# A change to a kernel

A Trainium2 kernel in Tile. Each change is traced through the code before it is run; then its result is given, and at the end why.

## The inputs

From the reference program:

~~~python
D_MODEL = 1024
BATCH = 1
SEQ = 512
DEPTH = 2
D_FF = 2816
N_HEADS = 16
N_KV_GROUPS = 2
HEADS_PER_GROUP = N_HEADS // N_KV_GROUPS
HEAD_DIM = 64
CMP_LEN = 32
CMP_STRIDE = 16
CMP_HIDDEN = 256
SEL_LEN = 64
N_SELECT = 16
WINDOW = 512
Q_BLOCK = 128
POOL_WINDOWS = (2, 4, 8, 16)
POOL_GROUP_DIM = 128
POOL_WIDTH = len(POOL_WINDOWS) * POOL_GROUP_DIM
N_BRANCHES = 2
Q_WIDTH = N_HEADS * HEAD_DIM
KV_WIDTH = N_KV_GROUPS * HEAD_DIM
N_NSA_GATES = 3 * N_HEADS
IN_SPLITS = (Q_WIDTH, KV_WIDTH, KV_WIDTH, KV_WIDTH, KV_WIDTH, KV_WIDTH, KV_WIDTH,
             N_NSA_GATES, POOL_WIDTH, N_BRANCHES * D_MODEL)
IN_WIDTH = sum(IN_SPLITS)
RMS_EPS = 1e-6
ALIBI_MAX_BIAS = 8.0
kernel_name = "hybrid_pool_nsa_macaron_gated"
_drawn_inputs = setup_inputs
def setup_inputs(seed: int = 0) -> dict:
    key = jax.random.key(seed)
    ks = jax.random.split(key, 24)
    def dense(k, shape, fan_in):
        return jax.random.normal(k, shape, jnp.float32) * (fan_in ** -0.5)
    def gain(k, shape):
        return 1.0 + 0.01 * jax.random.normal(k, shape, jnp.float32)
    L = DEPTH
    return {
        "x": jax.random.normal(ks[0], (BATCH, SEQ, D_MODEL), jnp.float32),
        "ffn1_norm": gain(ks[1], (L, D_MODEL)),
        "ffn1_w_gate": dense(ks[2], (L, D_MODEL, D_FF), D_MODEL),
        "ffn1_w_up": dense(ks[3], (L, D_MODEL, D_FF), D_MODEL),
        "ffn1_w_down": dense(ks[4], (L, D_FF, D_MODEL), D_FF),
        "mix_norm": gain(ks[5], (L, D_MODEL)),
        "w_in": dense(ks[6], (L, D_MODEL, IN_WIDTH), D_MODEL),
        "cmp_pos": 0.1 * jax.random.normal(ks[7], (L, CMP_LEN, HEAD_DIM), jnp.float32),
        "cmp_k_w1": dense(ks[8], (L, CMP_LEN * HEAD_DIM, CMP_HIDDEN), CMP_LEN * HEAD_DIM),
        "cmp_k_w2": dense(ks[9], (L, CMP_HIDDEN, HEAD_DIM), CMP_HIDDEN),
        "cmp_v_w1": dense(ks[10], (L, CMP_LEN * HEAD_DIM, CMP_HIDDEN), CMP_LEN * HEAD_DIM),
        "cmp_v_w2": dense(ks[11], (L, CMP_HIDDEN, HEAD_DIM), CMP_HIDDEN),
        "pool_w": dense(ks[12], (L, len(POOL_WINDOWS), POOL_GROUP_DIM, POOL_GROUP_DIM), POOL_GROUP_DIM),
        "pool_scale": 1.0 + 0.1 * jax.random.normal(ks[13], (L, POOL_WIDTH), jnp.float32),
        "w_branch_pool": dense(ks[14], (L, POOL_WIDTH, D_MODEL), POOL_WIDTH),
        "w_branch_nsa": dense(ks[15], (L, Q_WIDTH, D_MODEL), Q_WIDTH),
        "w_out": dense(ks[16], (L, D_MODEL, D_MODEL), D_MODEL),
        "ffn2_norm": gain(ks[17], (L, D_MODEL)),
        "ffn2_w_gate": dense(ks[18], (L, D_MODEL, D_FF), D_MODEL),
        "ffn2_w_up": dense(ks[19], (L, D_MODEL, D_FF), D_MODEL),
        "ffn2_w_down": dense(ks[20], (L, D_FF, D_MODEL), D_FF),
        "final_norm": gain(ks[21], (D_MODEL,)),
    }
def setup_inputs(seed=0):
    import zlib
    import numpy as np
    out = dict(_drawn_inputs(seed))
    spreads = {}
    factors = {'ffn1_norm': 8.0,
     'mix_norm': 7.584,
     'cmp_pos': 2.876,
     'ffn2_norm': 8.0,
     'final_norm': 5.479}
    for name, (base, spread) in spreads.items():
        noise = np.random.default_rng([zlib.crc32(name.encode()), seed]).standard_normal(out[name].shape)
        drawn = base * np.exp(spread * noise) if base else spread * noise
        out[name] = __import__('jax').numpy.asarray(drawn.astype(out[name].dtype))
    for name, factor in factors.items():
        out[name] = (out[name] * factor).astype(out[name].dtype)
    return out
~~~

## The kernel

This version passes the check below.

~~~python
from contextlib import ExitStack
import numpy as np
import concourse.bacc as _bacc
import concourse.bass as bass
import concourse.tile as tile
from concourse import mybir
from concourse.bass_utils import run_bass_kernel_spmd
from concourse.masks import make_identity
F32 = mybir.dt.float32
F32R = mybir.dt.float32r
AF = mybir.ActivationFunctionType
ALU = mybir.AluOpType
AX = mybir.AxisListType
P = 128
T = 512
TB = T // P
D = 1024
ND = D // P
DEPTH = 2
NFF = 2816 // P
H = 16
G = 2
DH = 64
NCMP = 31
EPS = 1e-6
MASKED = 1e30
OFF_KC, OFF_KS, OFF_KW, OFF_GATE = 1024, 1280, 1536, 1792
OFF_POOL, OFF_GP, OFF_GA = 1840, 2352, 3376
SLOPES = [float(np.float32(2.0 ** (-(h + 1) / 2))) for h in range(H)]
BANKS = {"mm": 2, "sc": 2, "pt": 3, "pv": 1}
FF_CHUNKS = ((0, 8), (8, 8), (16, 6))
ROWS = {"ffn1_norm": 0, "mix_norm": 16, "ffn2_norm": 32, "final_norm": 48,
        "pool_scale": 56, "cmp_pos": 64}
N_ROWS = 96
def f32(ap):
    return ap.bitcast(F32)
def bc(ap, axis, n):
    return ap.unsqueeze(axis).broadcast_to(
        list(ap.shape[:axis]) + [n] + list(ap.shape[axis:])
    )
class Trunk:
    def __init__(self, ctx, tc, io):
        self.tc, self.nc, self.io = tc, tc.nc, io
        self.dx, self.first = {}, None
        self.sb = ctx.enter_context(tc.tile_pool(name="sb", bufs=1))
        self.ps = ctx.enter_context(
            tc.tile_pool(name="ps", bufs=2, space=bass.MemoryType.PSUM)
        )
        self.dr = ctx.enter_context(
            tc.tile_pool(name="dr", bufs=1, space=bass.MemoryType.DRAM)
        )
    def unit(self, tag, bufs, dt=F32, name=None, shape=(P, T)):
        return self.sb.tile(list(shape), dt, tag=tag, bufs=bufs, name=name or tag)
    def whole(self, shape, name, bufs=1):
        n = int(np.prod(shape[1:]))
        t = self.unit(name, bufs, F32, name, (P, -(-n // 64) * 64))[:, :n]
        return t if len(shape) == 2 else t.rearrange("p (a b) -> p a b", a=shape[1])
    def s(self, name="s"):
        return self.unit("s", 5, F32, name)
    def pr(self, name="pr"):
        return self.unit("pr", 5, F32R, name)
    def big(self, dt, name):
        return self.unit("A", 3, dt, name, (P, 8, T))
    def sm(self, w, name="sm"):
        return self.unit("sm", 12, F32, name, (P, w))
    def bank(self, tag):
        return self.ps.tile([P, T], F32, tag=tag, bufs=BANKS[tag], name="ps_" + tag)
    def load(self, src, kt, cols):
        if self.first is not None:
            v, self.first = self.first, None
            return v
        raw = self.unit("wr", 3, F32, "wr", (P, 2048))
        v = raw[:, : kt * cols].rearrange("p (k c) -> p k c", k=kt)
        self.nc.sync.dma_start(v, src.rearrange("(k p) c -> p k c", p=P))
        return v
    def wsplit(self, v):
        a, b = v.shape[1], v.shape[2]
        out = []
        for nm in ("wh", "wl"):
            t = self.unit("w", 6, F32R, nm, (P, 1024))
            out.append(t[:, : a * b].rearrange("p (a b) -> p a b", a=a))
        hi, lo = out
        self.split(hi, lo, v)
        return hi, lo
    def split(self, hi, lo, src):
        self.nc.scalar.activation(hi, src, AF.Copy)
        self.nc.vector.tensor_sub(lo, src, f32(hi))
    def mm3(self, out, terms, first=True, last=True):
        n = len(terms)
        for i, (lh, ll, rh, rl) in enumerate(terms):
            self.nc.tensor.matmul(out, lh, rh, start=first and i == 0, stop=False)
            self.nc.tensor.matmul(out, lh, rl, start=False, stop=False)
            self.nc.tensor.matmul(out, ll, rh, start=False,
                                  stop=last and i == n - 1)
    def proj(self, tag, w, act):
        out = self.bank(tag)
        hi, lo = w
        self.mm3(
            out,
            [(hi[:, k], lo[:, k], act[k][0], act[k][1]) for k in range(hi.shape[1])],
        )
        return out
    def constants(self):
        nc, io = self.nc, self.io
        const = self.whole
        self.ident = const((P, P), "ident")
        make_identity(nc, self.ident)
        self.ones = const((P, P), "ones")
        nc.vector.memset(self.ones, 1.0)
        small = const((P, 64), "small")
        self.mhalf, self.qcol, self.block = (small[:, a:b] for a, b in ((0, 4), (4, 12), (12, 14)))
        self.ramp = [small[:, a : a + (2 << g)] for g, a in enumerate((16, 18, 22, 30))]
        nc.vector.memset(self.mhalf, -0.5)
        self.cols = const((P, N_ROWS), "cols")
    def load_columns(self, names):
        nc, io = self.nc, self.io
        rows = self.s("rows")[:, :P]
        r0 = min(ROWS[nm] for nm in names)
        n = 0
        for nm in names:
            src = io[nm]
            if nm == "cmp_pos":
                src = src.rearrange("l (a b) c -> (l a) (b c)", b=2)
            elif nm == "final_norm":
                src = src.rearrange("(k c) -> k c", c=P)
            else:
                src = src.rearrange("l (k c) -> (l k) c", c=P)
            r = ROWS[nm] - r0
            n = max(n, r + src.shape[0])
            nc.scalar.dma_start(rows[r : r + src.shape[0]], src)
        pt = self.bank("pv")
        nc.tensor.transpose(pt[:, :n], rows[:n], self.ident[:n, :n])
        nc.vector.tensor_copy(self.cols[:, r0 : r0 + n], pt[:, :n])
    def constants2(self):
        nc = self.nc
        const = self.whole
        self.dist = const((P, T), "dist")
        nc.gpsimd.iota(self.dist, pattern=[[-1, T]], base=384, channel_multiplier=1,
                       allow_small_or_imprecise_dtypes=True)
        nc.gpsimd.affine_select(out=self.dist, in_=self.dist, pattern=[[-1, T]],
                                compare_op=ALU.is_ge, fill=MASKED, base=384,
                                channel_multiplier=1)
        self.distc = const((P, T), "distc")
        for j in range(4):
            sl = self.distc[32 * j : 32 * j + 32]
            nc.gpsimd.iota(sl, pattern=[[1, T]], base=-31, channel_multiplier=-16,
                           allow_small_or_imprecise_dtypes=True)
            nc.gpsimd.affine_select(out=sl, in_=sl, pattern=[[1, T]],
                                    compare_op=ALU.is_ge, fill=MASKED, base=-31,
                                    channel_multiplier=-16)
        for h in range(H):
            e = h % 2
            nc.gpsimd.memset(self.qcol[e * DH : e * DH + DH, h // 2 : h // 2 + 1],
                             -(DH ** -0.5) / SLOPES[h])
        nc.gpsimd.memset(self.block, 0.0)
        for j in range(4):
            nc.gpsimd.memset(self.block[32 * j : 32 * j + 32, j % 2 : j % 2 + 1], 1.0)
        for g in range(4):
            for t in range(2 << g):
                nc.gpsimd.memset(self.ramp[g][:, t : t + 1],
                                 float(np.float32((2 << g) / (t + 1))))
    def gain(self, x, col):
        g = self.cols[:, col : col + 1]
        hi = self.unit("xg", 16, F32R, "xh")
        lo = self.unit("xg", 16, F32R, "xl")
        self.gained = (
            self.nc.scalar.activation(hi, x, AF.Copy, scale=g),
            self.nc.vector.scalar_tensor_tensor(lo, x, g, f32(hi), ALU.mult, ALU.subtract),
        )
        return hi, lo
    def norm_piece(self, d, x, row, split=True):
        nc = self.nc
        if d == 0:
            self.xnext = []
        if split:
            self.xnext.append(self.gain(x, row + d))
        if d == 0:
            self.acc = self.s("acc")
            nc.scalar.activation(self.acc, x, AF.Square)
        else:
            sq = self.s("sq")
            nc.scalar.activation(sq, x, AF.Square)
            nc.vector.tensor_add(self.acc, self.acc, sq)
        if d == ND - 1:
            self.xg, self.inv = self.xnext, None
    def stats(self):
        nc = self.nc
        st = self.bank("pv")
        for tb in range(TB):
            nc.tensor.matmul(st[:, 2 * tb : 2 * tb + 2], self.acc[:, tb * P : tb * P + P],
                             self.ones[:, :2], start=True, stop=True)
        self.inv_rms(st[:, : 2 * TB : 2])
        R = self.inv_rms_rows() if self.xg else None
        self.inv = (self.inv[0], R)
    @property
    def R(self):
        if self.inv is None:
            self.stats()
        return self.inv[1]
    @property
    def rcol(self):
        if self.inv is None:
            self.stats()
        return self.inv[0]
    def inv_rms(self, sums):
        v = self.sm(TB, "v")
        self.nc.vector.tensor_scalar(v, sums, 1.0 / D, EPS, ALU.mult, ALU.add)
        rcol = self.whole((P, TB), "rcol", 2)
        self.nc.gpsimd.tensor_tensor(rcol, v, self.mhalf, op=ALU.pow)
        self.inv = (rcol, None)
    def inv_rms_rows(self):
        nc = self.nc
        dg = self.s("dg").rearrange("p (b c) -> p b c", b=TB)
        nc.vector.tensor_mul(dg, bc(self.ident, 1, TB), bc(self.rcol, 2, P))
        rp = self.bank("pv")
        nc.tensor.matmul(rp, self.ones, dg.rearrange("p b c -> p (b c)"), start=True, stop=True)
        R = self.unit("R", 1, F32, "R")
        nc.vector.tensor_copy(R, rp)
        return R
    def run_steps(self, steps, nxt=0):
        fetches = [i for i, (f, _) in enumerate(steps) if f]
        for i, (_, run) in enumerate(steps):
            while nxt < len(fetches) and (nxt == 0 or fetches[nxt - 1] <= i):
                steps[fetches[nxt]][0]()
                nxt += 1
            run()
    def units(self, src, n, kt, cols, cut, use, rows=False, pre=None):
        steps = []
        per = (kt if rows else cols) // cut
        for b in range(n):
            box = {}
            for u in range(per):
                def fetch(b=b, u=u, box=box):
                    if u == 0:
                        box["raw"] = self.load(src(b), kt, cols)
                    raw, sl = box["raw"], slice(u * cut, u * cut + cut)
                    box[u] = self.wsplit(raw[:, sl] if rows else raw[:, :, sl])
                    if pre:
                        pre(b * per + u)
                def run(b=b, u=u, box=box):
                    use(b * per + u, box.pop(u))
                steps.append((fetch, run))
        return steps
    def ffn(self, wg, wu, wd, on_x):
        nc = self.nc
        steps = []
        for ci, (f0, nf) in enumerate(FF_CHUNKS):
            last = ci == len(FF_CHUNKS) - 1
            st = {"act": []}
            def cols(w, f0=f0):
                return lambda b: w[:, f0 * P + b * 256 : f0 * P + b * 256 + 256]
            def gate(i, w, st=st):
                g = self.proj("sc", w, self.xg)
                z = st[i] = self.s("z")
                nc.vector.tensor_mul(z, g, self.R)
                nc.scalar.activation(z, z, AF.Silu)
            def up(i, w, st=st):
                up = self.proj("pt", w, self.xg)
                if i % 4 == 0:
                    st["t"] = self.big(F32R, "act")
                z, u = st.pop(i), self.s("u")
                nc.vector.tensor_mul(u, up, self.R)
                nc.vector.tensor_mul(u, u, z)
                hi, lo = st["t"][:, i % 4], st["t"][:, 4 + i % 4]
                self.split(hi, lo, u)
                st["act"].append((hi, lo))
            def down(d, w, st=st, last=last):
                o = self.proj("mm", w, st["act"])
                x = self.x[d]
                nc.vector.scalar_tensor_tensor(x, o, 0.5, x, ALU.mult, ALU.add)
                if last:
                    on_x(d, x)
            g = self.units(cols(wg), nf // 2, 8, 256, P, gate)
            u = self.units(cols(wu), nf // 2, 8, 256, P, up)
            for i in range(0, nf, 2):
                steps += g[i : i + 2] + u[i : i + 2]
            steps += self.units(
                lambda b, f0=f0, nf=nf: wd[f0 * P : (f0 + nf) * P, b * 256 : b * 256 + 256],
                4, nf, 256, P, down)
        return steps
    def key_cmp_in(self, j, w):
        p = self.proj("mm", w, self.xg)
        xt = self.unit("pc", 2, F32, "Xc").rearrange("p (g t) -> p g t", g=G)
        for g in range(G):
            for par in range(2):
                rows = slice(g * DH, g * DH + DH)
                self.nc.vector.tensor_mul(xt[par * DH : par * DH + DH, g],
                                          p[rows, par::2], self.R[rows, par::2])
        self.Xc[j] = xt
    def keys(self, br, w):
        nc = self.nc
        p = self.proj("mm", w, self.xg)
        kk = self.s("kk")
        nc.vector.tensor_mul(kk, p, self.R)
        for g in range(G):
            same = slice(g * DH, g * DH + DH)
            other = slice(DH - g * DH, 2 * DH - g * DH)
            src, hi, lo = kk[same], self.KH[g], self.KL[g]
            nc.scalar.activation(hi[same, br], src, AF.Copy)
            nc.vector.tensor_sub(lo[same, br], src, f32(hi[same, br]))
            nc.scalar.activation(hi[other, br], src, AF.Copy)
            nc.vector.tensor_sub(lo[other, br], src, f32(hi[same, br]))
    def values(self, tb):
        nc = self.nc
        p = self.bank("mm")
        blk = slice(tb * P, tb * P + P)
        self.mm3(p[:, :304], [(xh[:, blk], xl[:, blk], self.wvh[:, k, :304],
                               self.wvl[:, k, :304]) for k, (xh, xl) in enumerate(self.xg)])
        pv = p[:, :256].rearrange("p (a c) -> p a c", a=4)
        r = self.rcol[:, tb : tb + 1]
        nc.scalar.activation(self.V[:, tb, :, 0], pv, AF.Copy, scale=r)
        nc.vector.scalar_tensor_tensor(self.V[:, tb, :, 1], pv, r,
                                       f32(self.V[:, tb, :, 0]), ALU.mult, ALU.subtract)
        nc.scalar.activation(self.gates[:, tb], p[:, 256:304], AF.Sigmoid, scale=r)
    def key_value_steps(self, l):
        nc = self.nc
        w_in = self.io["w_in"][l]
        self.Xc = [None, None]
        box = {}
        def fetch_kv(br):
            off = (OFF_KS, OFF_KW)[br]
            if br == 0:
                self.wvh, self.wvl = self.big(F32R, "wvh"), self.big(F32R, "wvl")
            raw = self.load(w_in[:, off : off + 256], 8, 256)
            box[br] = self.wsplit(raw[:, :, :P])
            c = slice(br * P, br * P + P)
            self.split(self.wvh[:, :, c], self.wvl[:, :, c], raw[:, :, P:])
            if br == 1:
                gr = self.s("gr")[:, : 8 * 48].rearrange("p (k c) -> p k c", k=8)
                nc.sync.dma_start(
                    gr, w_in[:, OFF_GATE : OFF_GATE + 48].rearrange("(k p) c -> p k c", p=P))
                self.split(self.wvh[:, :, 256:304], self.wvl[:, :, 256:304], gr)
        def run_kv(br):
            if br == 0:
                self.KH = [self.unit("K", 4, F32R, "KH", (P, 2, T)) for _ in range(G)]
                self.KL = [self.unit("K", 4, F32R, "KL", (P, 2, T)) for _ in range(G)]
            self.keys(br, box.pop(br))
        def run_v(tb):
            if tb == 0:
                self.V = self.unit("V", 1, F32R, "V", (P, TB, 4, 2, DH))
                self.gates = self.unit("gates", 1, F32, "gates", (P, TB, 48))
            self.values(tb)
        steps = self.units(lambda b: w_in[:, OFF_KC : OFF_KC + 256], 1, 8, 256, P, self.key_cmp_in)
        steps += [(lambda br=br: fetch_kv(br), lambda br=br: run_kv(br)) for br in range(2)]
        steps += [(None, lambda tb=tb: run_v(tb)) for tb in range(TB)]
        return steps
    def compress_steps(self, l, which):
        nc, io = self.nc, self.io
        w1 = io[("cmp_k_w1", "cmp_v_w1")[which]][l]
        w2 = io[("cmp_k_w2", "cmp_v_w2")[which]][l]
        pos = self.cols[:, ROWS["cmp_pos"] + 16 * l : ROWS["cmp_pos"] + 16 * l + 16]
        st = {}
        def blocks(i):
            X = self.Xc[which]
            bl = self.s("bl")[:, :256].rearrange("p (k m) -> p k m", k=4)
            nc.vector.memset(bl[:, :, 62:], 0.0)
            b4 = bl[:, :, :62].rearrange("p k (g n) -> p k g n", g=G)
            for g in range(G):
                src = bass.AP(tensor=X.tensor, offset=X[:, g, 4 * i : 4 * i + 1].offset,
                              ap=[list(X.ap[0]), [1, 4], [8, NCMP]])
                nc.vector.tensor_add(b4[:, :, g], src, bc(pos[:, 4 * i : 4 * i + 4], 2, NCMP))
            hl = self.pr("blk").rearrange("p (k r m) -> p k r m", k=4, r=2)
            self.split(hl[:, :, 0], hl[:, :, 1], bl)
            if i == 1:
                st["w2r"] = self.whole((P, 2, DH), "w2r")
                nc.sync.dma_start(st["w2r"], w2.rearrange("(c p) d -> p c d", p=P))
            st[i] = hl.rearrange("p k r m -> p k (r m)")
        def use(i, w):
            if i == 0:
                st["hid"] = self.bank("sc")
            bl = st.pop(i)
            for k in range(4):
                for part in range(2):
                    nc.tensor.matmul(st["hid"][:, :256], bl[:, k], w[part][:, k],
                                     start=i + k + part == 0, stop=i == 3 and k == 3 and part == 1)
        steps = self.units(lambda b: w1[b * 1024 : b * 1024 + 1024], 2, 8, 256, 4, use, rows=True,
                           pre=blocks)
        steps.append((None, lambda: self.compress_out(st["w2r"], st["hid"], which)))
        return steps
    def compress_out(self, w2r, hid, which):
        nc = self.nc
        hs = self.s("hs")[:62, :256]
        nc.scalar.activation(hs, hid[64:126, :256], AF.Copy)
        nc.vector.tensor_add(hs, hid[:62, :256], hs)
        nc.scalar.activation(hs, hs, AF.Gelu_apprx_tanh)
        tp = self.bank("pt")
        for c in range(2):
            nc.tensor.transpose(tp[:, c * 62 : c * 62 + 62], hs[:, c * P : c * P + P],
                                self.ident[:62, :62])
        w2h, w2l = self.pr("w2h"), self.pr("w2l")
        if which == 0:
            hh, hl = self.pr("hh")[:, :124], self.pr("hl")[:, :124]
            self.split(hh, hl, tp[:, :124])
            w2h, w2l = (w[:, :256].rearrange("p (c r d) -> p c r d", c=2, r=2)
                        for w in (w2h, w2l))
            self.split(w2h, w2l, bc(w2r, 2, 2))
            kp = self.bank("pv")
            self.mm3(kp[:, :62], [
                (w2h[:, c].rearrange("p r d -> p (r d)"), w2l[:, c].rearrange("p r d -> p (r d)"),
                 hh[:, c * 62 : c * 62 + 62], hl[:, c * 62 : c * 62 + 62]) for c in range(2)])
            self.Kc = []
            for g in range(G):
                kc = self.unit("Kc", 2, F32R, "Kc", (P, 2, 224))
                nc.gpsimd.memset(f32(kc), 0.0)
                self.split(kc[:, 0, 96:127], kc[:, 1, 96:127], kp[:, g * NCMP : g * NCMP + NCMP])
                self.Kc.append(kc)
            return
        hh, hl = (self.pr(n).rearrange("p (a j n) -> p a j n", a=4, j=4) for n in ("hh", "hl"))
        nc.gpsimd.memset(f32(hh), 0.0)
        nc.gpsimd.memset(f32(hl), 0.0)
        src = bc(tp[:, :124].rearrange("p (a n) -> p a n", a=4), 2, 4)
        for a in range(4):
            self.split(hh[:, a, :, :NCMP], hl[:, a, :, :NCMP], src[:, a])
        w2h, w2l = (w[:, :128].rearrange("p (c d) -> p c d", c=2) for w in (w2h, w2l))
        self.split(w2h, w2l, w2r)
        self.Vc = []
        for g in range(G):
            vp = self.bank("pv")
            self.mm3(vp[:, :DH], [
                (hh[:, 2 * c + g].rearrange("p j n -> p (j n)"),
                 hl[:, 2 * c + g].rearrange("p j n -> p (j n)"), w2h[:, c], w2l[:, c])
                for c in range(2)])
            vm = self.s("vm")[:, :128].rearrange("p (j d) -> p j d", j=2)
            nc.vector.tensor_mul(vm, bc(vp[:, :DH], 1, 2), bc(self.block, 2, DH))
            vc = self.unit("Vc", 2, F32R, "Vc", (P, 2, 2, DH))
            self.split(vc[:, :, 0], vc[:, :, 1], vm)
            self.Vc.append(vc)
    def pool_weights(self, l):
        nc = self.nc
        pw = self.s("pw").rearrange("p (g c) -> p g c", g=4)
        nc.sync.dma_start(pw, self.io["pool_w"][l].rearrange("g c d -> c g d"))
        self.pwh, self.pwl = (self.wvh[:, i : i + 4, 384:] for i in (0, 4))
        self.split(self.pwh, self.pwl, pw)
        self.mixed = self.big(F32R, "mixed")
    def pool_unit(self, l, g, w):
        nc = self.nc
        if g == 0:
            self.pool_weights(l)
        p = self.proj("mm", w, self.xg)
        u = self.s("u")
        nc.vector.tensor_mul(u, p, self.R)
        a = u
        for st in range(g + 1):
            sh = 1 << st
            b = self.s("win")
            nc.vector.tensor_copy(b[:, :sh], a[:, :sh])
            nc.vector.tensor_add(b[:, sh:], a[:, sh:], a[:, : T - sh])
            a = b
        n = 2 << g
        nc.vector.tensor_mul(a[:, :n], a[:, :n], self.ramp[g])
        nc.vector.scalar_tensor_tensor(a, a, 1.0 / n, u, ALU.mult, ALU.subtract)
        dh, dl = self.pr("dh"), self.pr("dl")
        self.split(dh, dl, a)
        self.delta[g] = (dh, dl)
    def pool_mix(self, l, g):
        nc = self.nc
        dh, dl = self.delta.pop(g)
        p = self.bank("mm")
        self.mm3(p, [(self.pwh[:, g], self.pwl[:, g], dh, dl)])
        sc = self.cols[:, ROWS["pool_scale"] + 4 * l + g : ROWS["pool_scale"] + 4 * l + g + 1]
        hi, lo = self.mixed[:, g], self.mixed[:, 4 + g]
        nc.scalar.activation(hi, p, AF.Copy, scale=sc)
        nc.vector.scalar_tensor_tensor(lo, p, sc, f32(hi), ALU.mult, ALU.subtract)
    def query_unit(self, m, w):
        nc = self.nc
        p = self.proj("mm", w, self.xg)
        qn = self.s("qn")
        nc.vector.scalar_tensor_tensor(qn, p, self.qcol[:, m : m + 1], self.R, ALU.mult, ALU.mult)
        for e in range(2):
            q = self.unit("x", 8, F32R, "q")
            me, other = slice(e * DH, e * DH + DH), slice(DH - e * DH, 2 * DH - e * DH)
            nc.scalar.activation(q[me], qn[me], AF.Copy)
            nc.vector.tensor_sub(q[other], qn[me], f32(q[me]))
            self.qs[2 * m + e] = q
    def cmp_probs(self, qd):
        nc = self.nc
        kc = self.Kc[qd // 2]
        sp = self.bank("sc")
        for j in range(4):
            for part in range(2):
                nc.tensor.matmul(sp, kc[:, part, 96 - 32 * j : 224 - 32 * j], self.qs[4 * qd + j],
                                 start=j + part == 0, stop=j == 3 and part == 1)
        st = self.s("st")
        nc.vector.tensor_add(st, sp, self.distc)
        tp = self.bank("pt")
        for qb in range(TB):
            nc.tensor.transpose(tp[:, qb * P : qb * P + P], st[:, qb * P : qb * P + P], self.ident)
        t3 = tp.rearrange("p (a n) -> p a n", n=32)
        m = self.sm(16, "mc")
        nc.vector.tensor_reduce(m, t3, axis=AX.X, op=ALU.min)
        nc.vector.tensor_scalar(m, m, 1e20, None, ALU.min)
        e = self.s("ec")
        e3 = e.rearrange("p (a n) -> p a n", n=32)
        nc.vector.tensor_sub(e3, t3, bc(m, 2, 32))
        for j in range(4):
            ej = e3[:, j::4]
            nc.scalar.activation(ej, ej, AF.Exp, scale=-SLOPES[4 * qd + j])
        c = self.sm(16, "cc")
        nc.vector.tensor_reduce(c, e3, axis=AX.X, op=ALU.add)
        nc.vector.tensor_scalar(c, c, 1e-30, None, ALU.max)
        nc.vector.reciprocal(c, c)
        c3 = c.rearrange("p (b j) -> p b j", j=4)
        nc.vector.tensor_mul(c3, c3, self.gates[:, :, 12 * qd : 12 * qd + 12 : 3])
        nc.gpsimd.tensor_mul(e3, e3, bc(c, 2, 32))
        tp = self.bank("pt")
        for qb in range(TB):
            nc.tensor.transpose(tp[:, qb * P : qb * P + P], e[:, qb * P : qb * P + P], self.ident)
        self.pc[qd] = []
        for e in range(2):
            pc = self.unit("pc", 2, F32R, "pc")
            me, other = slice(e * DH, e * DH + DH), slice(DH - e * DH, 2 * DH - e * DH)
            nc.scalar.activation(pc[me], tp[me], AF.Copy)
            nc.vector.tensor_sub(pc[other], tp[me], f32(pc[me]))
            self.pc[qd].append(pc)
    def head_probs(self, h):
        nc = self.nc
        g, q = h // 8, self.qs.pop(h)
        m, c = self.sm(8, "m"), self.sm(8, "c")
        probs = self.probs[h] = {}
        def slot():
            i = self.tpos % 16
            self.tpos += 1
            return self.tbuf[i // 8][:, i % 8]
        def softmax_num(t, sp, i, nk):
            nc.vector.tensor_tensor_reduce(t, sp, self.dist[:, T - nk :], SLOPES[h], 3e38,
                                           ALU.add, ALU.min, m[:, i : i + 1])
            nc.scalar.activation(t, t, AF.Exp, scale=-1.0, bias=m[:, i : i + 1],
                                 accum_out=c[:, i : i + 1])
        for qb in range(TB):
            nk = P * (qb + 1)
            qq = q[:, qb * P : qb * P + P]
            if qb < 2:
                sp = self.bank("sc")[:, : 2 * nk]
                for i, K in enumerate((self.KH[g], self.KL[g])):
                    nc.tensor.matmul(sp, qq, K[:, :, :nk], start=i == 0, stop=i == 1)
                t2 = slot()[:, : 2 * nk].rearrange("p (r k) -> p r k", r=2)
                s2 = sp.rearrange("p (r k) -> p r k", r=2)
                for br in range(2):
                    softmax_num(t2[:, br], s2[:, br], 2 * qb + br, nk)
                    probs[qb, br] = t2[:, br]
            else:
                for br in range(2):
                    sp = self.bank("sc")[:, :nk]
                    for i, K in enumerate((self.KH[g], self.KL[g])):
                        nc.tensor.matmul(sp, qq, K[:, br, :nk], start=i == 0, stop=i == 1)
                    t = slot()[:, :nk]
                    softmax_num(t, sp, 2 * qb + br, nk)
                    probs[qb, br] = t
            ci = c[:, 2 * qb : 2 * qb + 2]
            nc.vector.reciprocal(ci, ci)
            nc.vector.tensor_mul(ci, ci, self.gates[:, qb, 3 * h + 1 : 3 * h + 3])
            for br in range(2):
                t = probs[qb, br]
                nc.vector.tensor_scalar(t, t, ci[:, br : br + 1], None, ALU.mult)
    def head_out(self, h):
        nc = self.nc
        g, probs = h // 8, self.probs.pop(h)
        ops = []
        for br in range(2):
            for kbs in ((0,), (1,), (2, 3)):
                tp = self.bank("pt")
                w, place = 0, []
                for kb in kbs:
                    place.append((kb, w))
                    for qb in range(kb, TB):
                        nc.tensor.transpose(tp[:, w : w + P],
                                            probs[qb, br][:, kb * P : kb * P + P], self.ident)
                        w += P
                ph, pl = self.pr("ph"), self.pr("pl")
                self.split(ph[:, :w], pl[:, :w], tp[:, :w])
                for kb, w0 in place:
                    n = T - kb * P
                    for pp in (ph, pl):
                        ops.append((self.V[:, kb, 2 * br + g].rearrange("p a d -> p (a d)"),
                                    pp[:, w0 : w0 + n], n))
        ops.append((self.Vc[g][:, h % 2].rearrange("p a d -> p (a d)"),
                    self.pc[h // 4][h % 4 // 2], T))
        out = self.bank("pv")
        for i, (lhsT, rhs, n) in enumerate(ops):
            nc.tensor.matmul(out[:, T - n :], lhsT, rhs, start=i == 0, stop=i == len(ops) - 1)
        tmp = self.s("otmp")
        nc.scalar.activation(tmp[:DH], out[DH:], AF.Copy)
        r = (h % 2) * DH
        nc.vector.tensor_add(self.o[r : r + DH, h // 2], out[:DH], tmp[:DH])
    def mixer(self, l, on_x):
        nc, io = self.nc, self.io
        w_in = io["w_in"][l]
        def scratch(name):
            return self.dr.tile([ND, P, T], F32, tag=f"{name}{l}", name=f"{name}{l}")
        dx, dP, dB, dA = (scratch(n) for n in ("dx", "dP", "dB", "dA"))
        self.dx[l] = dx
        self.qs, self.pc, self.probs, self.delta = {}, {}, {}, {}
        def win(off):
            return lambda b: w_in[:, off + b * 256 : off + b * 256 + 256]
        def gate_to(dst):
            def use(d, w):
                p = self.proj("mm", w, self.xg)
                z = self.s("z")
                nc.vector.tensor_mul(z, p, self.R)
                nc.sync.dma_start(dst[d], z)
            return use
        def branch_pool(i, w):
            mixed = [(self.mixed[:, g], self.mixed[:, 4 + g]) for g in range(4)]
            for j in range(2):
                c = slice(j * P, j * P + P)
                p = self.proj("mm", (w[0][:, :, c], w[1][:, :, c]), mixed)
                z = self.s("bp")
                nc.scalar.activation(z, p, AF.Copy)
                nc.sync.dma_start(dB[2 * i + j], z)
        def pairs(off, use):
            return self.units(win(off), 4, 8, 256, P, use)
        q = pairs(0, self.query_unit)
        gp, ga = pairs(OFF_GP, gate_to(dP)), pairs(OFF_GA, gate_to(dA))
        u = self.units(win(OFF_POOL), 2, 8, 256, P, lambda g, w: self.pool_unit(l, g, w))
        bp = self.units(lambda b: io["w_branch_pool"][l][:, b * T : b * T + T], 2, 4, T, 256,
                        branch_pool)
        steps = self.key_value_steps(l)
        ck, cv = self.compress_steps(l, 0), self.compress_steps(l, 1)
        mix = [(None, lambda g=g: self.pool_mix(l, g)) for g in range(4)]
        steps += [ck[0], u[0], ck[1], u[1], ck[2], mix[0], u[2], ck[3], mix[1], u[3], cv[0],
                  mix[2], q[0], cv[1], ck[4], q[1], mix[3], cv[2], bp[0], cv[3], bp[1], cv[4],
                  bp[2]]
        def start():
            self.tbuf, self.tpos = [self.big(F32, "tbuf") for _ in range(2)], 0
            self.o = self.big(F32, "o")
        steps += [bp[3], (None, start)]
        fill = [gp[0:1] + q[2:3], gp[1:2] + q[3:4], gp[2:3], gp[3:4],
                gp[4:5] + q[4:5], gp[5:6] + q[5:6], gp[6:7], gp[7:8],
                ga[0:1] + q[6:7], ga[1:2] + q[7:8], ga[2:3], ga[3:4],
                ga[4:5], ga[5:6], ga[6:7], ga[7:8]]
        for h in range(H):
            if h % 4 == 0:
                steps.append((None, lambda h=h: self.cmp_probs(h // 4)))
            steps.append((None, lambda h=h: self.head_probs(h)))
            if h:
                steps.append((None, lambda h=h: self.head_out(h - 1)))
            steps += fill[h]
        steps.append((None, lambda: self.head_out(H - 1)))
        oh, merged, streams, nx = [], [], {}, [None] * ND
        box = {}
        def split_out():
            for k in range(ND):
                hi, lo = self.unit("xg", 16, F32R, "oh"), self.unit("xg", 16, F32R, "ol")
                self.split(hi, lo, self.o[:, k])
                oh.append((hi, lo))
            box["mh"], box["ml"] = self.big(F32R, "mh"), self.big(F32R, "ml")
        steps.append((None, split_out))
        def pre_nsa(d):
            tiles = [self.s("sA")] + [self.unit("pr", 5, F32, n) for n in ("sP", "bP")]
            for t, src in zip(tiles, (dA, dP, dB)):
                nc.sync.dma_start(t, src[d])
            for t in tiles[:2]:
                nc.scalar.activation(t, t, AF.Sigmoid)
            nc.gpsimd.tensor_mul(tiles[2], tiles[2], tiles[1])
            streams[d] = tiles
        def pre_nsa2(d):
            for i in ((0, 1) if d == 0 else (d + 1,)):
                if i < ND:
                    pre_nsa(i)
        def branch_nsa(d, w):
            p = self.proj("mm", w, oh)
            sA, _, mP = streams.pop(d)
            nc.vector.tensor_mul(sA, p, sA)
            nc.vector.tensor_add(sA, sA, mP)
            hi, lo = box["mh"][:, d], box["ml"][:, d]
            self.split(hi, lo, sA)
            merged.append((hi, lo))
        def pre_out(d):
            nx[d] = self.unit("x", 8, F32, "x")
            nc.sync.dma_start(nx[d], dx[d])
        def out(d, w):
            p = self.proj("mm", w, merged)
            nc.vector.tensor_add(nx[d], p, nx[d])
            on_x(d, nx[d])
            if d == ND - 1:
                self.x = nx
        def cols(name):
            return lambda b: io[name][l][:, b * 256 : b * 256 + 256]
        steps += self.units(cols("w_branch_nsa"), 4, 8, 256, P, branch_nsa, pre=pre_nsa2)
        steps += self.units(cols("w_out"), 4, 8, 256, P, out, pre=pre_out)
        return steps
    def run(self):
        nc, io = self.nc, self.io
        xin = self.big(F32, "xin").rearrange("p k t -> p (k t)").rearrange(
            "p (b c) -> p b c", b=TB)
        self.constants()
        self.load_columns(["ffn1_norm"])
        steps = self.steps()
        for i in range(4):
            nc.sync.dma_start(
                xin[:, :, i * 256 : i * 256 + 256],
                io["x"][0, :, i * 256 : i * 256 + 256].rearrange("(b p) c -> p b c", p=P),
            )
        self.first = self.unit("wr", 3, F32, "wr", (P, 2048)).rearrange("p (k c) -> p k c", k=8)
        for c in (slice(0, P), slice(P, 2 * P)):
            nc.sync.dma_start(self.first[:, :, c],
                              io["ffn1_w_gate"][0][:, c].rearrange("(k p) c -> p k c", p=P))
        self.x, self.xg = [self.unit("x", 8, F32, "x") for _ in range(ND)], []
        tps = []
        for d in range(ND):
            tp = self.bank(("mm", "sc", "pt", "mm", "sc", "pt", "pt", "pv")[d])
            for tb in range(TB):
                nc.tensor.transpose(tp[:, tb * P : tb * P + P],
                                    xin[:, tb, d * P : d * P + P], self.ident)
            self.xg.append(self.gain(tp, ROWS["ffn1_norm"] + d))
            tps.append(tp)
            if d == 5:
                with self.tc.issue_after(self.gained[0].ins), \
                        self.tc.issue_after(self.gained[1].ins):
                    steps[0][0]()
                    nc.vector.tensor_copy(self.x[1], tps[1])
        ms = self.sm(TB, "ms")
        sq = self.big(F32, "sq").rearrange("p k t -> p (k t)")[:, :D]
        with self.tc.issue_after(self.gained[0].ins), self.tc.issue_after(self.gained[1].ins):
            for d in (4, 0, 2, 7, 3, 5, 6):
                if d in (4, 7):
                    nc.scalar.activation(self.x[d], tps[d], AF.Copy)
                else:
                    nc.vector.tensor_copy(self.x[d], tps[d])
            steps[1][0]()
            for tb in range(TB):
                nc.scalar.activation(sq, xin[:, tb], AF.Square, accum_out=ms[:, tb : tb + 1])
            steps[2][0]()
        self.inv_rms(ms)
        self.inv = (self.inv[0], self.inv_rms_rows())
        self.load_columns(["mix_norm", "ffn2_norm", "final_norm", "pool_scale", "cmp_pos"])
        self.constants2()
        self.run_steps(steps, 3)
        self.stats()
        for d in range(ND):
            g = ROWS["final_norm"] + d
            nc.vector.tensor_scalar(self.x[d], self.x[d], self.cols[:, g : g + 1], None, ALU.mult)
        ot = [self.big(F32, "ot").rearrange("p k t -> p (k t)") for _ in range(2)]
        for tb in range(TB):
            row = ot[tb // 2][:, (tb % 2) * D : (tb % 2) * D + D]
            r = self.rcol[:, tb : tb + 1]
            for i in range(2):
                tp = self.bank(("mm", "sc", "pt", "mm", "sc", "pt", "pt", "mm")[2 * tb + i])
                for j in range(4):
                    nc.tensor.transpose(tp[:, j * P : j * P + P],
                                        self.x[4 * i + j][:, tb * P : tb * P + P], self.ident)
                dst = row[:, i * T : i * T + T]
                if i == 0:
                    nc.scalar.activation(dst, tp, AF.Copy, scale=r)
                else:
                    nc.vector.tensor_scalar(dst, tp, r, None, ALU.mult)
                nc.sync.dma_start(io["out"][0, tb * P : tb * P + P, i * T : i * T + T], dst)
    def steps(self):
        io = self.io
        steps = []
        for l in range(DEPTH):
            final = l == DEPTH - 1
            def to_mix(d, x, l=l):
                self.norm_piece(d, x, ROWS["mix_norm"] + 8 * l)
                self.nc.sync.dma_start(self.dx[l][d], x)
            def to_ffn2(d, x, l=l):
                self.norm_piece(d, x, ROWS["ffn2_norm"] + 8 * l)
            def to_next(d, x, l=l, final=final):
                self.norm_piece(d, x, ROWS["ffn1_norm"] + 8 * (l + 1), split=not final)
            f1, f2 = ([io[f"{n}_w_{m}"][l] for m in ("gate", "up", "down")]
                      for n in ("ffn1", "ffn2"))
            steps += self.ffn(*f1, to_mix) + self.mixer(l, to_ffn2) + self.ffn(*f2, to_next)
        return steps
def trunk(tc, io):
    with ExitStack() as ctx:
        Trunk(ctx, tc, io).run()
def kernel(**inputs):
    arrays = {n: np.ascontiguousarray(a) for n, a in inputs.items()}
    nc = _bacc.Bacc("TRN2", target_bir_lowering=False, num_devices=1)
    io = {
        n: nc.dram_tensor(f"in_{n}_dram", a.shape, mybir.dt.from_np(a.dtype),
                          kind="ExternalInput").ap()
        for n, a in arrays.items()
    }
    io["out"] = nc.dram_tensor("out_0_dram", arrays["x"].shape,
                               mybir.dt.from_np(arrays["x"].dtype), kind="ExternalOutput").ap()
    with tile.TileContext(nc) as tc:
        trunk(tc, io)
    r = run_bass_kernel_spmd(nc, [{f"in_{n}_dram": a for n, a in arrays.items()}], core_ids=[0])
    return r.results[0]["out_0_dram"]
~~~

## The check

Each version is built for the chip and then run in the instruction-level simulator with its race detector on. The run must end, and the outputs must be finite and agree with the reference within bounds. A version can fail by a data race, a semaphore race, a deadlock, NaN or inf, wrong values, a read of memory that it has not written, or a refusal by the build. The simulator fills memory that was never written with NaN and refuses most reads of bytes that still belong to an earlier tile. Tile gives a tile its slot at its first write; tiles of one tag take their slots in the order in which the code first writes them, while other ready work may be reordered; a deadlock over slots is found when the kernel is built.

## Change 1, to the kernel above

~~~diff
--- before.py
+++ after.py
@@ -83,8 +83,9 @@
         self.split(hi, lo, v)
         return hi, lo
     def split(self, hi, lo, src):
-        self.nc.scalar.activation(hi, src, AF.Copy)
+        first = self.nc.scalar.activation(hi, src, AF.Copy)
         self.nc.vector.tensor_sub(lo, src, f32(hi))
+        return first
     def mm3(self, out, terms, first=True, last=True):
         n = len(terms)
         for i, (lh, ll, rh, rl) in enumerate(terms):
@@ -641,23 +642,31 @@
         def split_out():
             for k in range(ND):
                 hi, lo = self.unit("xg", 16, F32R, "oh"), self.unit("xg", 16, F32R, "ol")
-                self.split(hi, lo, self.o[:, k])
+                box["last"] = self.split(hi, lo, self.o[:, k])
                 oh.append((hi, lo))
+            pre_nsa(0)
+            pre_nsa(1)
             box["mh"], box["ml"] = self.big(F32R, "mh"), self.big(F32R, "ml")
         steps.append((None, split_out))
         def pre_nsa(d):
             tiles = [self.s("sA")] + [self.unit("pr", 5, F32, n) for n in ("sP", "bP")]
             for t, src in zip(tiles, (dA, dP, dB)):
                 nc.sync.dma_start(t, src[d])
-            for t in tiles[:2]:
-                nc.scalar.activation(t, t, AF.Sigmoid)
-            nc.gpsimd.tensor_mul(tiles[2], tiles[2], tiles[1])
             streams[d] = tiles
         def pre_nsa2(d):
-            for i in ((0, 1) if d == 0 else (d + 1,)):
-                if i < ND:
-                    pre_nsa(i)
+            if 0 < d < ND - 1:
+                pre_nsa(d + 1)
+        def gate_streams(d):
+            for t in streams[d][:2]:
+                nc.scalar.activation(t, t, AF.Sigmoid)
+            nc.gpsimd.tensor_mul(streams[d][2], streams[d][2], streams[d][1])
         def branch_nsa(d, w):
+            if d == 0:
+                with self.tc.issue_after(box["last"].ins):
+                    gate_streams(0)
+                    gate_streams(1)
+            elif d < ND - 1:
+                gate_streams(d + 1)
             p = self.proj("mm", w, oh)
             sA, _, mP = streams.pop(d)
             nc.vector.tensor_mul(sA, p, sA)
~~~

### Trace

1. The diff, in order.
- `split` now returns the result of its ScalarE activation; no buffer changes.
- `split_out` stores that result in `box["last"]` on each of 8 trips, then calls `pre_nsa(0)` and `pre_nsa(1)` before naming `mh`/`ml` (tag `A`).
- `pre_nsa` keeps three loads per d (`sA` in tag `s`, `sP` and `bP` in tag `pr`, 5 slots each) and loses the two sigmoids and the gpsimd multiply.
- `pre_nsa2` does nothing for d = 0 and d = 7, and calls `pre_nsa(d + 1)` for d = 1..6.
- `gate_streams` holds the removed sigmoids and multiply.
- `branch_nsa(0)` gates streams 0 and 1 under `issue_after(box["last"].ins)`; d = 1..6 gates d + 1.

2. The returned value. `gain` already stores `scalar.activation(...)` in `self.gained`, and `run` uses `self.gained[0].ins`. The object therefore has `.ins`. Other callers of `split` discard the value.

3. Names. `split_out` calls `pre_nsa`, which is defined below it in `mixer`. Both are closures that run only from `run_steps`, after `mixer` has returned, so the name is bound. `box` and `streams` are created per `mixer` call; the `box` in `units` is a different local.

4. When each fetch runs. `run_steps` performs fetch n + 1 just before the run of the step owning fetch n.
- The step with a fetch before branch unit 0 is `ga[7]`, so unit 0's fetch runs before `ga[7]`, `head_out(15)` and `split_out`. It calls `pre_nsa2(0)`, now empty.
- Unit 1's fetch runs just before `branch_nsa(0)`, after `split_out`. It calls `pre_nsa(2)`.
- In general, before the run of d, `pre_nsa(d + 2)` has been traced, for d up to 5.
- Streams 0 and 1 come from `split_out`, 2..7 from fetches 1..6. Each is made exactly once.

5. Is each stream gated exactly once before its use?
- Run 0 gates 0 and 1, then pops 0.
- Run 1 gates 2, which fetch 1 created before run 0.
- Run 3 gates 4, which fetch 3 created before run 2.
- Run 6 gates 7, which fetch 6 created before run 5. Run 7 gates nothing and pops 7.
The range `d < ND - 1` closes the last trip. `sA` is sigmoided before `tensor_mul(sA, p, sA)`, and `bP` is multiplied before `tensor_add(sA, sA, mP)`; the same tiles are touched, so Tile tracks both dependences.

6. Do the loads read finished DRAM? `dA[0]` and `dA[1]` are written by the `ga[0]` and `ga[1]` runs, `dP` by `gp`, `dB` by `branch_pool`, all traced earlier. `dA[7]` is written by the `ga[7]` run; `pre_nsa(7)` is traced before run 5, later still. They are pool tiles in DRAM, whose accesses Tile orders with semaphores.

7. Slots of `pr`: the tight place. After `split_out` the tag holds sP0, bP0, sP1, bP1. Before run 0, `pre_nsa(2)` adds sP2 (fifth) and bP2 (sixth of five). Does this close a cycle?
- bP2 needs one slot freed. The earliest is sP0's, whose last reader is `gpsimd.tensor_mul` of `gate_streams(0)`, traced later, in run 0.
- That multiply needs sP0 and bP0 loaded and the sigmoid of sP0. Both loads precede bP2 in tag order. The sigmoid is held behind the last `oh` split, which needs `self.o` and the `xg` slots.
- Those wait for `head_out(15)` and the last `proj` that reads `self.xg`. The `ph`/`pl` tiles of `head_out(15)` are first written before sP0 in the code, so none queues behind bP2.
- Hence bP2 waits for the multiply and the multiply does not wait for bP2.

8. Can Tile place an allocation whose freeing instruction is traced afterwards? Tag `pc` answers it. It has 2 slots. `cmp_probs(1)` runs at h = 4 before `head_out(3)`, which still reads `self.pc[0][1]`. The second `pc` of qd 1 therefore waits for a release traced later, and the code before the change builds. The stated scheduling rule agrees: first writes of one tag are kept in order, while other ready work may be reordered.

9. Could bP2's load block its own release on the sync queue? Behind it come weight loads for unit 2 onward and later streams. The multiply for stream 0 needs none of them. sA0, whose sigmoid precedes that of sP0 in code, has its slot from tag `s`, where earlier holders are such as `z` and `otmp`, consumed by work already traced. No waiting chain returns to bP2.

10. Later trips of `pr`. Before run 1, with run 0 traced: live are bP1, sP2, bP2 plus sP3 and bP3, which makes five. Before run 3: bP3, sP4, bP4, sP5, bP5, again five. At run 7 only bP7 remains. From trip 1 on no sixth tile is needed, even if slots were reused strictly in rotation: sP3 would take bP0's place, freed in run 0, and bP3 sP1's.

11. Slots of `s`. Live are sA(d), sA(d+1), sA(d+2): three of five. `branch_nsa` allocates none. `acc` and `sq` of `norm_piece` come in `out`, after sA7 in code.

12. The `issue_after` edges. They tie ScalarE sigmoids of streams 0 and 1 to the k = 7 activation, traced earlier. The edge points forward, and step 7 shows the activation waits on no gate. The gpsimd multiplies lie on another engine and get only data dependences, which Tile supplies as semaphores. Sigmoids of streams 2..7 may be moved; each still follows its own load.

13. Other memories. `mh` and `ml` take tag `A` at their first write in run 0, as `tbuf` tiles free after `head_out(15)`; naming them after `pre_nsa` changes no order within that tag. The gpsimd multiply still has only SBUF operands; the Trainium skill's PSUM page bars that engine from PSUM, and no PSUM operand enters. Shapes are `[P, T]` fp32 as before, and pools do not grow.

14. Weighing. No step gave a fault. The riskiest access is the load into bP2, a sixth `pr` tile requested before the release of sP0 is traced. It is closed by `gate_streams(0)` in `branch_nsa(0)`, which depends on nothing behind that load. The forecast is that the build finds a schedule and the values, computed by the same arithmetic, agree; the residual risk is a slot deadlock in the build.

Verdict before the run: it passes the check (chance of passing: 89 in 100).

### Result

The version passed the check. It also gave the right result on a Trainium2 chip.

## Why change 1 passed

A near version deadlocked:

~~~text
DeadlockException: Deadlock detected!
Tile w2r_12270 (needed by I-12271, InstDMACopy from kernel.py::367) is waiting for a slot of tag 'w2r' (without tag= or offset=, a tile's tag is its name) of pool 'sb' (bufs=1); all of that tag's slots are held by w2r_11982.
Tile ps_pt_6379 (needed by I-6380, InstMatmult from kernel.py::567) is waiting for a slot of tag 'pt' of pool 'ps' (bufs=3); all of that tag's slots are held by ps_pt_6354, ps_pt_6363, ps_pt_6371.
Tile pl_6360 (needed by I-6362, InstTensorTensor from kernel.py::87) is waiting for a slot of tag 'pr' of pool 'sb' (bufs=5); all of that tag's slots are held by bP_6316, bP_6322, ph_6359, sP_6315, sP_6321.
[cut]
~~~

From that version to this one:

~~~diff
--- before.py
+++ after.py
@@ -645,4 +645,6 @@
                 box["last"] = self.split(hi, lo, self.o[:, k])
                 oh.append((hi, lo))
+            pre_nsa(0)
+            pre_nsa(1)
             box["mh"], box["ml"] = self.big(F32R, "mh"), self.big(F32R, "ml")
         steps.append((None, split_out))
@@ -653,7 +655,6 @@
             streams[d] = tiles
         def pre_nsa2(d):
-            for i in ((0, 1) if d == 0 else (d + 1,)):
-                if i < ND:
-                    pre_nsa(i)
+            if 0 < d < ND - 1:
+                pre_nsa(d + 1)
         def gate_streams(d):
             for t in streams[d][:2]:
~~~

The place most likely to break is tag `pr`, 5 slots. `pre_nsa` takes two of them per stream. `bP` is held until the `tensor_add` of its own `branch_nsa`, and in this change the sigmoids and the multiplies that free `sP` of streams 0 and 1 are traced in `branch_nsa(0)` under `issue_after(box["last"].ins)`. That instruction is the last split of `self.o`, so no `pr` slot of streams 0 and 1 comes free before `head_out(15)` has finished. What keeps it right is that `pre_nsa(0)` and `pre_nsa(1)` stand in `split_out`, after `head_out(15)` has first written all its `ph` and `pl`.

The near version loaded both streams from `pre_nsa2(0)`. `run_steps` performs that fetch before the run of `ga[7]`, hence before `head_out(15)`. Four of five slots were taken, `ph` took the fifth, and `pl` had none. The message lists exactly this: `pl_6360` waits on `pr`, held by `sP_6315`, `bP_6316`, `sP_6321`, `bP_6322` and `ph_6359`. The head is likely 15, since the message does not name it. The `pt` and `w2r` waits are likely consequences.

The rule, from the stated slot order and the code: tiles of one tag take slots in code order, and in the near version the release depends on a later tile of the tag. The kernel before the change traced sigmoids and multiply inside `pre_nsa`, with no edge to the split, so `sP` could come free early.

The trace in hindsight. The forecast was right. Step 7 decided it: it placed the `ph`/`pl` of `head_out(15)` before sP0 and showed that the sixth tile, bP2, waits on `gate_streams(0)`, which waits on nothing behind bP2. The near version's message is that order reversed. Recounts agree: four tiles after `split_out`, bP2 the sixth of five, five live before runs 1 and 3, streams 2..7 from fetches 1..6, three `sA` of five. The pass settles the residual doubt about a slot deadlock in the build, and step 8's question whether a release traced later can serve an allocation. The right result on the chip was also reported.

To carry over. When the work that frees a prefetched tile is moved later and tied behind another instruction, list the tiles of the same tag that this instruction still needs, and check that they are first written before the prefetch or that enough slots remain for them.
